# A change to a kernel

A Trainium2 kernel in raw Bass. Each change is traced through the code before it is run; then its result is given, and at the end why.

## The inputs

From the reference program:

~~~python
D_MODEL = 1024
BATCH = 1
SEQ = 512
DEPTH = 2
EPS = 1e-6
N_EVEN = (DEPTH + 1) // 2
N_ODD = DEPTH // 2
A_WIDTH = D_MODEL // 2
A_GROUPS = 8
CONV_A_WIDTH = 31
B_WIDTH = D_MODEL // 2
B_HEADS = 4
B_HEAD_DIM = B_WIDTH // B_HEADS
CHUNK = 128
EVEN_IN = 2 * A_WIDTH + 2 * B_WIDTH
EVEN_MIX = A_WIDTH + B_WIDTH
C_WIDTH = D_MODEL
CONV_C_WIDTH = 3
ODD_IN = 3 * C_WIDTH
PEER_HEADS = 8
N_KEYS = 128
N_EXPERTS = N_KEYS * N_KEYS
D_KEY = 256
D_KEY_HALF = D_KEY // 2
PEER_TOPK = 16
PEER_CHUNK = 128
kernel_name = "hybrid_conv_gmlp_shortconv_peer_adaln"
_drawn_inputs = setup_inputs
def setup_inputs(seed: int = 0) -> dict:
    key = jax.random.key(seed)
    ks = jax.random.split(key, 32)
    f32 = jnp.float32
    nrm = lambda k, shape, s: jax.random.normal(k, shape, f32) * s
    D = D_MODEL
    return {
        "x": nrm(ks[0], (BATCH, SEQ, D), 1.0),
        "c": nrm(ks[1], (BATCH, D), 1.0),
        "mod_w": nrm(ks[2], (DEPTH, D, 6 * D), 0.5 * D ** -0.5),
        "mod_b": nrm(ks[3], (DEPTH, 6 * D), 0.02),
        "norm1_g": 1.0 + nrm(ks[4], (DEPTH, D), 0.02),
        "norm2_g": 1.0 + nrm(ks[5], (DEPTH, D), 0.02),
        "ev_w_in": nrm(ks[6], (N_EVEN, D, EVEN_IN), D ** -0.5),
        "ev_conv_w": nrm(ks[7], (N_EVEN, CONV_A_WIDTH, A_WIDTH), CONV_A_WIDTH ** -0.5),
        "ev_conv_b": nrm(ks[8], (N_EVEN, A_WIDTH), 0.02),
        "ev_cln_g": 1.0 + nrm(ks[9], (N_EVEN, A_WIDTH), 0.02),
        "ev_cln_b": nrm(ks[10], (N_EVEN, A_WIDTH), 0.02),
        "ev_gln_g": 1.0 + nrm(ks[11], (N_EVEN, B_WIDTH), 0.02),
        "ev_gln_b": nrm(ks[12], (N_EVEN, B_WIDTH), 0.02),
        "ev_ws": nrm(ks[13], (N_EVEN, B_HEADS, CHUNK, CHUNK), CHUNK ** -0.5),
        "ev_bs": nrm(ks[14], (N_EVEN, B_HEADS, CHUNK), 0.02),
        "ev_w_out": nrm(ks[15], (N_EVEN, EVEN_MIX, D), EVEN_MIX ** -0.5),
        "od_w_in": nrm(ks[16], (N_ODD, D, ODD_IN), D ** -0.5),
        "od_conv_w": nrm(ks[17], (N_ODD, CONV_C_WIDTH, C_WIDTH), CONV_C_WIDTH ** -0.5),
        "od_w_out": nrm(ks[18], (N_ODD, C_WIDTH, D), C_WIDTH ** -0.5),
        "pk_wq": nrm(ks[19], (DEPTH, D, PEER_HEADS * D_KEY), D ** -0.5),
        "pk_subkeys": nrm(ks[20], (DEPTH, 2, N_KEYS, D_KEY_HALF), D_KEY_HALF ** -0.5),
        "pk_u": nrm(ks[21], (DEPTH, N_EXPERTS, D), D ** -0.5),
        "pk_v": nrm(ks[22], (DEPTH, N_EXPERTS, D), 1.0),
        "final_g": 1.0 + nrm(ks[23], (D,), 0.02),
    }
def setup_inputs(seed=0):
    import zlib
    import numpy as np
    out = dict(_drawn_inputs(seed))
    spreads = {}
    factors = {'ev_cln_g': 3.003,
     'ev_cln_b': 3.17,
     'ev_gln_g': 3.475,
     'ev_gln_b': 3.734,
     'ev_bs': 3.338,
     'final_g': 2.901}
    for name, (base, spread) in spreads.items():
        noise = np.random.default_rng([zlib.crc32(name.encode()), seed]).standard_normal(out[name].shape)
        drawn = base * np.exp(spread * noise) if base else spread * noise
        out[name] = __import__('jax').numpy.asarray(drawn.astype(out[name].dtype))
    for name, factor in factors.items():
        out[name] = (out[name] * factor).astype(out[name].dtype)
    return out
~~~

## The kernel

This version passes the check below. Parts that the changes do not touch are left out, as marked.

~~~python
from contextlib import ExitStack
import numpy as np
import concourse.bass as bass
from concourse import mybir
F32 = mybir.dt.float32
F32R = mybir.dt.float32r
BF16 = mybir.dt.bfloat16
U32 = mybir.dt.uint32
I32 = mybir.dt.int32
ALU = mybir.AluOpType
ACT = mybir.ActivationFunctionType
AX_X = mybir.AxisListType.X
P = 128
D = 1024
KC = D // P
T = 512
EPS = 1e-6
AC = 512 // P
TAPS = 31
HEADS = 8
TOPK = 16
NK = 128
TB = T // P
LOWEST = -3.0e38
MOD = 2 * 6 * KC
MOD_A = 2 * KC
MOD_G = KC
MOD_B = MOD_G + 2 * KC
MOD_C = MOD - MOD_A - MOD_B
MOD_A_RING = 12
MOD_B_RING = 4
MOD_G_LAG = 5
MOD_C_ROUNDS = MOD_C // 2
EV_IN, EV_OUT, OD_IN, OD_OUT = 16, KC, 3 * KC, KC
Q_TILES, EXPERT_TILES = 2 * HEADS, NK
BASE = {}
EVAC = {}
# ... lines 38 to 41 left out
    BASE[_name], EVAC[_name] = _g, _b
    _g += _n
    _b += _n * _banked
TILES = _g
RING = 4
assert all(b % RING == 0 for b in BASE.values())
TILES_PER_BLOCK = 12
GROUP = 8
HALF = 64
ROWS = [(a, TOPK // (a + 1)) for a in range(TOPK // 2)]
OFFS = np.cumsum([0] + [n for _, n in ROWS]).tolist()
NCAND = OFFS[-1] + TOPK // 2
COLS = {}
# ... lines 55 to 60 left out
NCOLS = _c
def build(nc, stream, mod_rows, x_in, c_in, cols_in, sk_in, ws_in, bs_in, out, act_dram, gate_dram):
    with ExitStack() as ctx:
        def sb(name, shape, dt=F32):
            return ctx.enter_context(nc.sbuf_tensor(name, shape, dt))
        def sem(name):
            return ctx.enter_context(nc.semaphore(name))
        ps = [ctx.enter_context(nc.psum_tensor(f"bank{i}", [P, 512], F32)) for i in range(8)]
# ... lines 69 to 113 left out
        root_t = sb("root_t", [P, 2 * TB])
        def part(at, *dims):
            n = int(np.prod(dims))
            v = shared[:, at:at + n]
            if len(dims) == 2:
                return v.rearrange("p (a b) -> p a b", a=dims[0])
            if len(dims) == 3:
                return v.rearrange("p (a b c) -> p a b c", a=dims[0], b=dims[1])
            return v
        sq = part(0, KC, T)
        mod_a_ring = part(KC * T, MOD_A_RING, D)
        PAD = TAPS - 1
# ... lines 126 to 138 left out
        y_slot = part(12416, 2, T)
        q = part(0, Q_TILES, T)
        work = part(0, 2 * HEADS, NK)
        work2 = part(2048, 2 * HEADS, NK)
        pick = part(4096, TOPK, NCAND)
        scores = part(8192, TB, 2 * HEADS, NK)
        gate_st = part(0, 2, NK, HALF)
        g_ring = part(0, RING, T)
        prod = part(2048, 2, T)
        mod_c_ring = part(4096, 2, D)
        mod_b_ring = [oh_j[:].rearrange("p a b c d -> p (a b c d)").bitcast(F32)[:, i * D:(i + 1) * D] for i in range(3)]
        mod_b_ring.append(oh_i[:].rearrange("p a b c -> p (a b c)").bitcast(F32))
        stat = act_ring
        ld = [sem(f"ld{i}") for i in range(RING)]
        act_st = [sem(f"act_st{i}") for i in range(RING)]
        act_ld = [sem(f"act_ld{i}") for i in range(RING)]
        g_ld = [sem(f"g_ld{i}") for i in range(RING)]
        mod_a_ld = [sem(f"mod_a_ld{i}") for i in range(MOD_A_RING)]
        mod_b_ld = [sem(f"mod_b_ld{i}") for i in range(MOD_B_RING)]
        mod_c_ld = [sem(f"mod_c_ld{i}") for i in range(2)]
        g_st = [sem(f"g_st{i}") for i in range(2)]
        names = ("mod_g_prod inputs late_inputs c_in consts ws_ready mod_a_done mod_b_done mod_c_done c_ready mod_ready hi_ready lo_ready tile_done evac hh_ready hl_ready "
                 "x_ready sq_ready ssum diag_ready inv_ready t_ready glu_done act_chain dve_chain pool_chain "
                 "tap conv_done ln_mm ln_sqd centred scaled ln_out v_tr v_tok_ready mixed mixed_read bout "
                 "top_step out_ready stored sc_mm sc_ev topk exp_in exp_out tr_mm tr_read "
                 "oh_ready g_mm g_ev p_ready ph_ready pl_ready z_free").split()
        S = {n: sem(n) for n in names}
        def col(name, i):
            return cols[:, COLS[name] + i:COLS[name] + i + 1]
        def modc(l, which, k):
            i = l * 6 * KC + which * KC + k
            return mod[:, i:i + 1]
        def glu_in(c, which):
            return (z, z_more)[c // 2][:, 2 * (c % 2) + which, :]
        def out_bank(k):
            return ps[(k + 5) % 8][:]
        block = ctx.enter_context(nc.Block())
        @block.sync
        def _(sp):
            sp.dma_start(c_row[:], c_in).then_inc(S["c_in"], 16)
            sp.dma_start(x[:], x_in).then_inc(S["inputs"], 16)
            for i in range(MOD_A):
                if i >= MOD_A_RING:
                    sp.wait_ge(S["mod_a_done"], i - MOD_A_RING + 1)
                sp.dma_start(mod_a_ring[:, i % MOD_A_RING, :], mod_rows[MOD_A_ORDER[i]]
                             ).then_inc(mod_a_ld[i % MOD_A_RING], 16)
            def load(grp, s):
                sp.wait_ge(S["hi_ready"], grp * RING + s - RING + 1)
                sp.wait_ge(S["lo_ready"], grp * RING + s - RING + 1)
                sp.dma_start(w_raw[:, s, :], stream[grp * RING + s]).then_inc(ld[s], 16)
            for s in range(RING):
                sp.dma_start(w_raw[:, s, :], stream[s]).then_inc(ld[s], 16)
            sp.dma_start(sk[:], sk_in).then_inc(S["late_inputs"], 16)
            sp.dma_start(ws[:], ws_in).then_inc(S["late_inputs"], 16)
            sp.dma_start(bs[:], bs_in).then_inc(S["late_inputs"], 16)
            def load_mod_b(m):
                s = m % MOD_B_RING
                if m >= MOD_B_RING:
                    sp.wait_ge(S["mod_b_done"], m - MOD_B_RING + 1)
                sp.dma_start(mod_b_ring[s], mod_rows[MOD_A + m]).then_inc(mod_b_ld[s], 16)
            for m in range(MOD_B_RING):
                load_mod_b(m)
            at = BASE["ev_out"] // RING + 1
            for g in range(RING, at * RING):
                load(g // RING, g % RING)
                m = g - MOD_G_LAG - 2
                if MOD_B_RING <= m < MOD_G + MOD_B_RING:
                    load_mod_b(m)
            for k in range(KC):
                load(at + k // RING, k % RING)
                for m in range(MOD_G + MOD_B_RING + 2 * k, MOD_G + MOD_B_RING + 2 * k + 2):
                    if m < MOD_B:
                        load_mod_b(m)
            at += KC // RING
            for l in range(2):
                first = BASE[f"v{l}"] // RING
                with sp.Fori(at, first) as i:
                    for s in range(RING):
                        load(i, s)
                def load_products(j4, s):
                    sp.dma_start(act_ring[:, s, :], act_dram[j4 * RING + s]).then_inc(act_ld[s], 16)
                    sp.dma_start(g_ring[:, s, :].rearrange("p (b t) -> p b t", t=HALF),
                                 gate_dram[:, :, j4 * RING + s, :].rearrange("b p t -> p b t")
                                 ).then_inc(g_ld[s], 16)
                for s in range(RING):
                    load(first, s)
                for r in range(2):
                    sp.wait_ge(g_st[r], 16 * ((l + 1) * T // HALF // 2 + 1))
                for s in range(RING):
                    sp.wait_ge(act_st[s], 16 * (l + 1) * EXPERT_TILES // RING)
                    load_products(0, s)
                def expert_loads(i):
                    for s in range(RING):
                        load(i + first, s)
                        sp.wait_ge(S["p_ready"], i * RING + (l * EXPERT_TILES + s - RING + 1))
                        load_products(i, s)
                rounds = 0
                if l == 0:
                    rounds = MOD_C_ROUNDS
                    for s in range(2):
                        sp.dma_start(mod_c_ring[:, s, :], mod_rows[MOD_A + MOD_B + s]).then_inc(mod_c_ld[s], 16)
                    with sp.Fori(1, rounds) as i:
                        expert_loads(i)
                        for s in range(2):
                            sp.wait_ge(S["mod_c_done"], i * 2 + s - 1)
                            sp.dma_start(mod_c_ring[:, s, :], mod_rows[i * 2 + (MOD_A + MOD_B + s)]
                                         ).then_inc(mod_c_ld[s], 16)
                with sp.Fori(max(rounds, 1), EXPERT_TILES // RING) as i:
                    expert_loads(i)
                at = first + EXPERT_TILES // RING
            for k in range(KC):
                sp.wait_ge(S["out_ready"], k + 1)
                sp.dma_start(out[:, k, :], sq[:, k, :]).then_inc(S["stored"], 16)
            sp.wait_ge(S["stored"], 16 * KC)
        @block.gpsimd
        def _(pool):
# ... lines 255 to 258 left out
            nc.gpsimd.affine_select(out=ident[:], in_=ident[:], compare_op=ALU.not_equal, fill=1.0, base=0,
                                    pattern=[[-1, P]], channel_multiplier=1).then_inc(S["consts"], 1)
            def make_lo(grp, s):
                pool.wait_ge(S["hi_ready"], grp * RING + s + 1)
                nc.gpsimd.tensor_tensor(w_lo[:, s % 2, :], w_raw[:, s, :], w_hi[:, s % 2, :].bitcast(F32),
                                        ALU.subtract).then_inc(S["lo_ready"], 1)
            for s in range(RING):
                make_lo(0, s)
            pool.wait_ge(S["late_inputs"], 16 * N_LATE_INPUTS)
            nc.gpsimd.affine_select(out=ws[:], in_=ws[:], compare_op=ALU.is_ge, fill=0.0, base=0,
                                    pattern=[[0, AC], [1, P]], channel_multiplier=-1).then_inc(S["ws_ready"], 1)
            mixer_out = BASE["ev_out"] // RING
            for g in range(RING, EV_IN):
                make_lo(g // RING, g % RING)
                m = g - MOD_G_LAG
                if 0 <= m < MOD_G:
                    tile = mod_b_ring[m % MOD_B_RING]
                    pool.wait_ge(mod_b_ld[m % MOD_B_RING], 16 * (m // MOD_B_RING + 1))
                    nc.gpsimd.tensor_tensor(tile, tile, c_row[:], ALU.mult).then_inc(S["mod_g_prod"], 1)
            for s in range(RING):
                if s == 2:
                    for c in range(AC):
                        pool.wait_ge(S["hh_ready"], KC + c + 1)
                        nc.gpsimd.tensor_tensor(h_lo[:, c, :], conv[:, c, :], h_hi[:, c, :].bitcast(F32), ALU.subtract
                                                ).then_inc(S["hl_ready"], 1)
                make_lo(mixer_out, s)
            with pool.Fori(mixer_out + 1, TILES // RING) as i:
# ... lines 286 to 288 left out
        def _(act):
            chain = [0]
            def link(ins):
                chain[0] += 1
                ins.then_inc(S["act_chain"], 1)
                act.wait_ge(S["act_chain"], chain[0])
            def make_hi(grp, s, first=False):
                grp, s = grp + s // RING, s % RING
                act.wait_ge(ld[s], grp * 16 + 16)
                if not first:
                    act.wait_ge(S["tile_done"], grp * RING + s - 1)
                nc.scalar.activation(w_hi[:, s % 2, :], w_raw[:, s, :], ACT.Copy).then_inc(S["hi_ready"], 1)
            def evacuate(grp, s, dst, func, bank, **kw):
                act.wait_ge(S["tile_done"], grp * RING + s + 1)
                nc.scalar.activation(dst, ps[bank][:], func, **kw).then_inc(S["evac"], 1)
            def step(g, dst, func, **kw):
                evacuate(g // RING, g % RING, dst, func, g % 2, **kw)
                make_hi(g // RING, g % RING + 2)
            def square(k):
                nc.scalar.activation(sq[:, k, :], x[:, k, :], ACT.Square).then_inc(S["sq_ready"], 1)
            def norm_act(n, shift):
                if n and n not in RESIDUAL:
                    for k in range(KC):
                        act.wait_ge(S["x_ready"], XR[n] - KC + k + 1)
                        square(k)
                if shift is None:
                    return
                for k in range(KC):
                    act.wait_ge(S["t_ready"], n * KC + k + 1)
                    nc.scalar.activation(h_hi[:, k, :], sq[:, k, :], ACT.Identity, bias=shift(k)
                                         ).then_inc(S["hh_ready"], 1)
            def ln_squares(m, src):
                for c in range(AC):
                    act.wait_ge(S["centred"], m * AC + c + 1)
                    nc.scalar.activation(ln_sq[m][:, c, :], src[:, c, :], ACT.Square).then_inc(S["ln_sqd"], 1)
            def residual_act(name, l):
                base, had = BASE[name], XR[{"ev_out": 0, "od_out": 2}[name]]
                for k in range(KC):
                    step(base + k, y_slot[:, k % 2, :], ACT.Identity, scale=modc(l, 2, k))
                    if k:
                        act.wait_ge(S["x_ready"], had + k)
                        square(k - 1)
                act.wait_ge(S["x_ready"], had + KC)
                square(KC - 1)
            def peer_act(l):
                base = BASE[f"q{l}"]
                for i in range(Q_TILES):
                    step(base + i, q[:, i, :], ACT.Copy)
                for grp in range(TB * 4):
                    act.wait_ge(S["sc_mm"], l * TB * 4 + grp + 1)
                    nc.scalar.copy(scores[:, grp // 4, 4 * (grp % 4):4 * (grp % 4) + 4, :],
                                   ps[2 + grp % 2][:].rearrange("p (a b) -> p a b", a=4)
                                   ).then_inc(S["sc_ev"], 1)
                first = BASE[f"u{l}"] // RING
                def expert_step(grp, s):
                    rounds = grp + l * EXPERT_TILES // RING
                    if not (isinstance(grp, int) and grp == 0 and l == 0):
                        act.wait_ge(act_st[s], rounds * 16)
                    evacuate(grp + first, s, act_ring[:, s, :], ACT.Gelu, s % 2)
                    make_hi(grp + first, s + 2)
                    act.wait_ge(S["evac"], EVAC[f"u{l}"] + grp * RING + s + 1)
                    act.dma_start(act_dram[grp * RING + s], act_ring[:, s, :]).then_inc(act_st[s], 16)
                per = TILES_PER_BLOCK // RING
                def block_steps(b, skip=0):
                    for r in range(skip, per):
                        if r == per - 1:
                            act.wait_ge(S["exp_in"], l * TB + b + 1)
                            nc.scalar.activation(gate[:], best_v[:], ACT.Exp).then_inc(S["exp_out"], 1)
                        for s in range(RING):
                            expert_step(b * per + r, s)
                for s in range(RING):
                    expert_step(0, s)
                block_steps(0, 1)
                with act.Fori(1, TB) as b:
                    block_steps(b)
                at = TB * per
                for s in range(RING):
                    expert_step(at, s)
                at += 1
                with act.Fori(0, TB) as b:
                    for half in range(2):
                        act.wait_ge(g_st[half], b * 16 + (l * TB + 1) * 16)
                        with act.Fori(0, HALF // GROUP // RING) as r:
                            for s in range(RING):
                                expert_step(b * 4 + half * 2 + r + at, s)
                                for w in range(2):
                                    act.wait_ge(S["g_mm"], b * 32 + r * 8 + (l * 2 * T // GROUP + half * 16 + 2 * s + w + 1))
                                    nc.scalar.copy(
                                        gate_st[:, half, :, bass.ds(r * (RING * GROUP) + (s * GROUP + 4 * w), 4)]
                                        .rearrange("p j t -> p t j"),
                                        ps[2 + w][:].rearrange("p (t j) -> p t j", t=4)).then_inc(S["g_ev"], 1)
                        act.wait_ge(S["g_ev"], b * 32 + (l * 2 * T // GROUP + half * 16 + 16 + 2))
                        act.dma_start(gate_dram[b * 2 + half], gate_st[:, half, :, :]).then_inc(g_st[half], 16)
                at += T // GROUP // RING
                with act.Fori(at, EXPERT_TILES // RING) as i:
                    for s in range(RING):
                        expert_step(i, s)
                first = BASE[f"v{l}"] // RING
                def prod_hi(grp, s, head=False):
                    grp, s = grp + s // RING, s % RING
                    act.wait_ge(S["p_ready"], grp * RING + (l * EXPERT_TILES + s + 1))
                    if not head:
                        act.wait_ge(S["tile_done"], (grp + first) * RING + s - 1)
                    nc.scalar.activation(h_hi[:, s % 2, :], prod[:, s % 2, :], ACT.Copy).then_inc(S["ph_ready"], 1)
                prod_hi(0, 0, True)
                last = EXPERT_TILES // RING - 1
                with act.Fori(0, last) as i:
                    for s in range(RING):
                        prod_hi(i, s + 1)
                        make_hi(i + first, s + 2)
                for s in range(RING):
                    if s < RING - 1:
                        prod_hi(last, s + 1)
                    if (last + first) * RING + s + 2 < TILES:
                        make_hi(last + first, s + 2)
            act.dma_start(cols[:], cols_in).then_inc(S["inputs"], 16)
            for half in range(2):
                act.sem_inc(g_st[half], 16)
            act.sem_inc(S["g_ev"], 2)
            act.wait_ge(S["c_in"], 16)
            nc.scalar.activation(c_row[:], c_row[:], ACT.Silu).then_inc(S["c_ready"], 1)
            act.wait_ge(S["inputs"], 16 * N_INPUTS)
            for k in range(KC):
                square(k)
            make_hi(0, 0, True)
            make_hi(0, 1, True)
            act.wait_ge(S["mod_ready"], 1)
            norm_act(0, lambda k: modc(0, 0, k))
            for g in range(EV_IN):
                c, which = g // 2, g % 2
                if c < AC:
                    step(g, glu_in(c, which), (ACT.Copy, ACT.Sigmoid)[which])
                elif g < 3 * AC:
                    step(g, v_c[:, g - 2 * AC, :], ACT.Gelu)
                else:
                    step(g, u_c[:, g - 3 * AC, :], ACT.Gelu)
                m = g - MOD_G_LAG
                if 0 <= m < MOD_G:
                    act.wait_ge(S["mod_g_prod"], m + 1)
                    tile = mod_b_ring[m % MOD_B_RING]
                    nc.scalar.activation(tile, tile, ACT.Copy, accum_out=mod[:, MOD_A + m:MOD_A + m + 1]
                                         ).then_inc(S["mod_b_done"], 1)
                if g == EV_IN - 2:
                    ln_squares(0, v_c)
# ... lines 433 to 444 left out
            for c in range(AC):
                nc.scalar.activation(h_hi[:, c, :], conv[:, c, :], ACT.Copy).then_inc(S["hh_ready"], 1)
            for c in range(AC):
                act.wait_ge(S["bout"], c + 1)
                nc.scalar.activation(h_hi[:, AC + c, :], u_c[:, c, :], ACT.Copy).then_inc(S["hh_ready"], 1)
            act.wait_ge(S["mod_ready"], 2)
            residual_act("ev_out", 0)
            norm_act(1, lambda k: modc(0, 3, k))
# ... lines 453 to 461 left out
            for c in range(KC):
                act.wait_ge(S["z_free"], c + 1)
                nc.scalar.activation(h_hi[:, c, :], y_c[:, c, :], ACT.Copy).then_inc(S["hh_ready"], 1)
            residual_act("od_out", 1)
            norm_act(3, lambda k: modc(1, 3, k))
# ... lines 467 to 469 left out
        def _(dve):
            chain = [0]
            def link(ins, plus=0):
                chain[0] += 1
                ins.then_inc(S["dve_chain"], 1)
                dve.wait_ge(S["dve_chain"], plus + chain[0])
            V = nc.vector
            def take_diagonal(m, bank, width):
                for b in range(TB):
                    ins = V.scalar_tensor_tensor(out=stat[:, 2 + m, b * P:(b + 1) * P],
                                                 in0=ps[bank][:, b * P:(b + 1) * P], scalar=1.0 / width, in1=ident[:],
                                                 op0=ALU.mult, op1=ALU.mult,
                                                 accum_out=var_c[:, m * TB + b:m * TB + b + 1])
                return ins
# ... lines 484 to 498 left out
            def norm_root(n):
                dve.wait_ge(S["ssum"], n + 1)
                link(take_diagonal(0, 5, D))
                inverse_roots(1)
            def norm_dve(n, gain_col, shift):
# ... lines 504 to 506 left out
                for k in range(KC + 2):
                    if k < KC and n:
                        V.scalar_tensor_tensor(out=sq[:, k, :], in0=x[:, k, :], scalar=gain_col(k),
                                               in1=ps[5][:], op0=ALU.mult, op1=ALU.mult
                                               ).then_inc(S["t_ready"] if shift else S["out_ready"], 1)
                    if k >= 2 and shift:
                        c = k - 2
                        dve.wait_ge(S["hh_ready"], HR[n] + c + 1)
                        V.scalar_tensor_tensor(out=h_lo[:, c, :], in0=sq[:, c, :], scalar=shift(c),
                                               in1=h_hi[:, c, :].bitcast(F32), op0=ALU.add, op1=ALU.subtract
                                               ).then_inc(S["hl_ready"], 1)
            def ln_centre(m, src):
                dve.wait_ge(S["ln_mm"], 2 * m + 1)
                link(V.tensor_scalar(stat[:, m, :], ps[ln_bank[m]][:], 1.0 / (AC * P), None, ALU.mult))
                for c in range(AC):
                    V.tensor_tensor(src[:, c, :], src[:, c, :], stat[:, m, :], ALU.subtract
                                    ).then_inc(S["centred"], 1)
            def ln_scale(m, src, gain_name):
                dve.wait_ge(S["inv_ready"], ROOTS_BEFORE[1] - 2 + m + 1)
                for c in range(AC):
                    V.scalar_tensor_tensor(out=src[:, c, :], in0=src[:, c, :], scalar=col(gain_name, c),
                                           in1=ps[ln_bank[m]][:], op0=ALU.mult, op1=ALU.mult
                                           ).then_inc(S["scaled"], 1)
            def mod_row_sum(w, dst):
                return V.scalar_tensor_tensor(out=w, in0=w, scalar=1.0, in1=c_row[:], op0=ALU.mult, op1=ALU.mult,
                                              accum_out=dst)
            def mod_b(m):
                s = m % MOD_B_RING
                dve.wait_ge(mod_b_ld[s], 16 * (m // MOD_B_RING + 1))
                mod_row_sum(mod_b_ring[s], mod[:, MOD_A + m:MOD_A + m + 1]).then_inc(S["mod_b_done"], 1)
            def residual_dve(name):
                for k in range(KC):
                    if name == "ev_out":
                        mod_b(MOD_G + 2 * k)
                        mod_b(MOD_G + 2 * k + 1)
                    dve.wait_ge(S["evac"], EVAC[name] + k + 1)
                    V.tensor_tensor(x[:, k, :], x[:, k, :], y_slot[:, k % 2, :], ALU.add).then_inc(S["x_ready"], 1)
            def peer_dve(l):
                LINKS = 20
# ... lines 546 to 548 left out
                    def chained(ins):
                        link(ins, plus)
                    def then_top(ins):
                        link(ins, plus)
                        dve.sem_inc(S["top_step"], 1)
# ... lines 554 to 629 left out
                def one_hots(r, s, head):
                    if not head:
                        dve.wait_ge(S["g_mm"], r * 4 + (2 * (groups + s) - 2))
                    V.tensor_tensor(oh_i[:, s, :, :], iota_bf[:].unsqueeze(1).to_broadcast([P, GROUP, NK]),
                                    i_t[:, bass.ds(r * (2 * GROUP) + s * GROUP, GROUP)].unsqueeze(2)
                                    .to_broadcast([P, GROUP, NK]), ALU.is_equal)
                    for n in range(GROUP):
                        t = bass.ds(r * (2 * GROUP) + (s * GROUP + n), 1)
                        for w in range(3):
                            ins = V.tensor_scalar(oh_j[:, s, n, w, :], iota_bf[:], j_t[:, t], gate_t[:, w, t],
                                                  ALU.is_equal, ALU.mult)
                    ins.then_inc(S["oh_ready"], 1)
# ... lines 642 to 647 left out
                def gated(grp, s, head=False):
                    grp, s = grp + s // RING, s % RING
                    dve.wait_ge(act_ld[s], grp * 16 + (l * EXPERT_TILES // RING + 1) * 16)
                    dve.wait_ge(g_ld[s], grp * 16 + (l * EXPERT_TILES // RING + 1) * 16)
                    if not head:
                        dve.wait_ge(S["pl_ready"], grp * RING + (l * EXPERT_TILES + s - 1))
                    V.tensor_tensor(prod[:, s % 2, :], act_ring[:, s, :], g_ring[:, s, :], ALU.mult
                                    ).then_inc(S["p_ready"], 1)
                def prod_lo(grp, s):
                    dve.wait_ge(S["ph_ready"], grp * RING + (l * EXPERT_TILES + s + 1))
                    V.tensor_tensor(h_lo[:, s % 2, :], prod[:, s % 2, :], h_hi[:, s % 2, :].bitcast(F32),
                                    ALU.subtract).then_inc(S["pl_ready"], 1)
                gated(0, 0, True)
                gated(0, 1, True)
                last = EXPERT_TILES // RING - 1
                def products(i):
                    for s in range(RING):
                        prod_lo(i, s)
                        gated(i, s + 2)
                rounds = 0
                if l == 0:
                    rounds = MOD_C_ROUNDS
                    with dve.Fori(0, rounds) as i:
                        products(i)
                        for s in range(2):
                            dve.wait_ge(mod_c_ld[s], i * 16 + 16)
                            mod_row_sum(mod_c_ring[:, s, :], mod[:, bass.ds(i * 2 + (MOD - MOD_C + s), 1)]
                                        ).then_inc(S["mod_c_done"], 1)
                with dve.Fori(rounds, last) as i:
                    products(i)
                if l == 0:
                    dve.wait_ge(S["mod_c_done"], MOD_C)
                    add_bias(MOD_A + MOD_B, MOD_C, mod[:, MOD_A + MOD_B:MOD])
                    norm_gain(2)
                    norm_gain(3).then_inc(S["mod_ready"], 1)
                    dve.wait_ge(S["mod_ready"], 4)
                for s in range(RING):
                    prod_lo(last, s)
                    if s < 2:
                        gated(last, s + 2)
                dve.wait_ge(S["tile_done"], first + EXPERT_TILES)
                for k in range(KC):
                    ins = V.scalar_tensor_tensor(out=x[:, k, :], in0=out_bank(k), scalar=modc(l, 5, k), in1=x[:, k, :],
                                                 op0=ALU.mult, op1=ALU.add)
                    ins.then_inc(S["x_ready"], 1)
            def add_bias(at, n, src):
                link(V.tensor_tensor(mod[:, at:at + n], src, cols[:, COLS["mod_b"] + at:COLS["mod_b"] + at + n],
                                     ALU.add))
            def norm_gain(n):
                l, which = n // 2, n % 2
                at = l * 6 * KC + (1 + 3 * which) * KC
                name = COLS[("norm1_g", "norm2_g")[which]] + l * KC
                return V.scalar_tensor_tensor(out=gain[:, n, :], in0=mod[:, at:at + KC], scalar=1.0,
                                              in1=cols[:, name:name + KC], op0=ALU.add, op1=ALU.mult)
            def mod_a(i):
                m = MOD_A_ORDER[i]
                dve.wait_ge(mod_a_ld[i % MOD_A_RING], 16 * (i // MOD_A_RING + 1))
                mod_row_sum(mod_a_ring[:, i % MOD_A_RING, :], mod[:, m:m + 1]).then_inc(S["mod_a_done"], 1)
            dve.wait_ge(S["consts"], 1)
            V.tensor_copy(iota_bf[:], iota_i[:])
            V.tensor_copy(iota_f[:], iota_i[:])
            dve.wait_ge(S["inputs"], 16 * N_INPUTS)
            dve.wait_ge(S["c_ready"], 1)
            for i in range(KC):
                mod_a(i)
            norm_root(0)
            dve.wait_ge(S["mod_a_done"], KC)
            add_bias(KC, KC, mod[:, KC:2 * KC])
            link(norm_gain(0))
# ... lines 717 to 721 left out
            for i in range(KC + 1, 2 * KC):
                mod_a(i)
            dve.wait_ge(S["mod_a_done"], MOD_A)
            add_bias(0, KC, mod[:, 0:KC])
            dve.sem_inc(S["mod_ready"], 1)
            norm_dve(0, None, lambda k: modc(0, 0, k))
            dve.wait_ge(S["hl_ready"], KC)
            link(V.memset(a_pad[:, :, 0:PAD], 0.0))
            def convolve(c):
                dve.wait_ge(S["evac"], 2 * c + 2)
                V.tensor_tensor(a_pad[:, c, PAD:PAD + T], glu_in(c, 0), glu_in(c, 1), ALU.mult
                                ).then_inc(S["glu_done"], 1)
# ... lines 734 to 759 left out
            ln_scale(1, conv, "cln_g")
            dve.wait_ge(S["mod_b_done"], MOD_G)
            add_bias(MOD_A, MOD_G, mod[:, MOD_A:MOD_A + MOD_G])
            dve.sem_inc(S["mod_ready"], 1)
            dve.wait_ge(S["ws_ready"], 1)
            for c in range(AC):
                dve.wait_ge(S["mixed"], c + 1)
# ... lines 767 to 770 left out
                V.tensor_tensor(u_c[:, c, :], u_c[:, c, :], z[:, c % 2, :], ALU.mult).then_inc(S["bout"], 1)
            dve.wait_ge(S["hl_ready"], KC + AC)
            for c in range(AC, KC):
                dve.wait_ge(S["hh_ready"], KC + c + 1)
                V.tensor_tensor(h_lo[:, c, :], u_c[:, c - AC, :], h_hi[:, c, :].bitcast(F32), ALU.subtract
                                ).then_inc(S["hl_ready"], 1)
            residual_dve("ev_out")
            dve.wait_ge(S["mod_b_done"], MOD_B)
            add_bias(MOD_A + MOD_G, MOD_B - MOD_G, mod[:, MOD_A + MOD_G:MOD_A + MOD_B])
            norm_gain(1).then_inc(S["mod_ready"], 1)
            dve.wait_ge(S["mod_ready"], 3)
            norm_dve(1, lambda k: gain[:, 1, k:k + 1], lambda k: modc(0, 3, k))
            peer_dve(0)
            norm_dve(2, lambda k: gain[:, 2, k:k + 1], lambda k: modc(1, 0, k))
            dve.wait_ge(S["hl_ready"], HR[2] + KC)
            link(V.memset(m_pad[:, :, 0:2], 0.0))
            for c in range(KC):
                m = c % 2
                dve.wait_ge(S["evac"], EVAC["od_in"] + 3 * c + 3)
                link(V.tensor_tensor(m_pad[:, m, 2:2 + T], zc[:, 0, :], zc[:, 1, :], ALU.mult))
                link(V.tensor_scalar(y_c[:, c, :], m_pad[:, m, 0:T], col("od_conv_w", 3 * c), None, ALU.mult))
# ... lines 792 to 797 left out
            for c in range(KC):
                dve.wait_ge(S["hh_ready"], 3 * KC + KC + c + 1)
                V.tensor_tensor(h_lo[:, c, :], y_c[:, c, :], h_hi[:, c, :].bitcast(F32), ALU.subtract
                                ).then_inc(S["hl_ready"], 1)
            residual_dve("od_out")
            norm_dve(3, lambda k: gain[:, 3, k:k + 1], lambda k: modc(1, 3, k))
# ... lines 804 to 806 left out
        def _(pe):
            MM = nc.tensor.matmul
            def operands_ready(grp, s):
                pe.wait_ge(S["hi_ready"], grp * RING + s + 1)
                pe.wait_ge(S["lo_ready"], grp * RING + s + 1)
            def project(grp, s, banked, operand=None):
                operands_ready(grp, s)
                if banked is not None:
                    pe.wait_ge(S["evac"], banked - 1)
                o = ps[s % 2][:]
                for k in range(KC):
                    hi = w_hi[:, s % 2, k * P:(k + 1) * P]
                    lo = w_lo[:, s % 2, k * P:(k + 1) * P]
                    if operand is not None:
                        pe.wait_ge(S["hh_ready"], operand * KC + k + 1)
                    MM(o, hi, h_hi[:, k, :], start=(k == 0), stop=False)
                    MM(o, lo, h_hi[:, k, :], start=False, stop=False)
                    if operand is not None:
                        pe.wait_ge(S["hl_ready"], operand * KC + k + 1)
                    ins = MM(o, hi, h_lo[:, k, :], start=False, stop=(k == KC - 1))
                ins.then_inc(S["tile_done"], 1)
            def projections(name, n, operand):
                g, b = BASE[name] // RING, EVAC[name]
                for s in range(RING):
                    project(g, s, None if b + s < 2 else b + s, operand if s == 0 else None)
                with pe.Fori(1, n // RING) as i:
                    for s in range(RING):
                        project(i + g, s, i * RING + (b + s))
            def projections_and_squares(name, operand, n):
                g, b = BASE[name] // RING, EVAC[name]
                for k in range(KC + 2):
                    if k < KC:
                        project(g + k // RING, k % RING, b + k, operand if k == 0 else None)
                    if k >= 2:
                        square_sum(n, k - 2)
            def square_sum(n, k):
                pe.wait_ge(S["sq_ready"], n * KC + k + 1)
                ins = MM(ps[5][:], ones[:], sq[:, k, :], start=(k == 0), stop=(k == KC - 1))
                if k == KC - 1:
                    ins.then_inc(S["ssum"], 1)
                    spread_roots(ROOTS_BEFORE[n], 5)
            def spread_roots(done, bank, m=0):
                pe.wait_ge(S["diag_ready"], done + 1)
                for b in range(TB):
                    ins = MM(ps[bank][:, b * P:(b + 1) * P], ones[:], stat[:, m, b * P:(b + 1) * P],
                             start=True, stop=True)
                ins.then_inc(S["inv_ready"], 1)
            def sum_squares(n):
                for k in range(KC):
                    square_sum(n, k)
            def ln_sum(m, src, ready, had):
                for c in range(AC):
                    pe.wait_ge(ready, had + c + 1)
                    ins = MM(ps[ln_bank[m]][:], ones[:], src[:, c, :], start=(c == 0), stop=(c == AC - 1))
                ins.then_inc(S["ln_mm"], 1)
            def peer_pe(l):
                projections(f"q{l}", Q_TILES, 2 + 3 * l)
                pe.wait_ge(S["evac"], EVAC[f"u{l}"])
                for grp in range(TB * 4):
                    b = grp // 4
# ... lines 867 to 875 left out
                with pe.Fori(0, TB) as b:
# ... lines 877 to 882 left out
                    nc.tensor.transpose(ps[4][:, 2 * P:3 * P], gate[:].rearrange("p h k -> p (h k)"), ident[:]
                                        ).then_inc(S["tr_mm"], 1)
                at = TB * per
                for s in range(RING):
                    project(at + first, s, banked + at * RING + s)
                at += 1
                groups = l * T // GROUP
                with pe.Fori(0, T // GROUP // RING) as r:
                    for s in range(RING):
                        project(r + (at + first), s, r * RING + (banked + at * RING + s))
                        pe.wait_ge(S["oh_ready"], r * RING + (groups + s + 1))
                        for w in range(2):
# ... lines 895 to 898 left out
                                             oh_j[:, s % 2, 4 * w + n, p3, :], start=(p3 == 0), stop=(p3 == 2))
                            ins.then_inc(S["g_mm"], 1)
                at += T // GROUP // RING
                with pe.Fori(0, EXPERT_TILES // RING - at) as i:
                    for s in range(RING):
                        project(i + (at + first), s, i * RING + (banked + at * RING + s))
                first = BASE[f"v{l}"] // RING
                pe.wait_ge(S["g_ev"], (l + 1) * 2 * T // GROUP + 2)
                pe.wait_ge(S["evac"], banked + EXPERT_TILES - 1)
                def accumulate(grp, s, start, stop):
                    operands_ready(grp + first, s)
                    pe.wait_ge(S["ph_ready"], grp * RING + (l * EXPERT_TILES + s + 1))
                    pe.wait_ge(S["pl_ready"], grp * RING + (l * EXPERT_TILES + s + 1))
                    for k in range(KC):
                        hi = w_hi[:, s % 2, k * P:(k + 1) * P]
                        lo = w_lo[:, s % 2, k * P:(k + 1) * P]
                        if start and k == 4:
                            pe.wait_ge(S["evac"], banked + EXPERT_TILES)
                        MM(out_bank(k), hi, h_hi[:, s % 2, :], start=start, stop=False)
                        MM(out_bank(k), hi, h_lo[:, s % 2, :], start=False, stop=False)
                        ins = MM(out_bank(k), lo, h_hi[:, s % 2, :], start=False, stop=stop)
                    ins.then_inc(S["tile_done"], 1)
                last = EXPERT_TILES // RING - 1
                for s in range(RING):
                    accumulate(0, s, s == 0, False)
                with pe.Fori(1, last) as i:
                    for s in range(RING):
                        accumulate(i, s, False, False)
                for s in range(RING):
                    accumulate(last, s, False, s == RING - 1)
            pe.wait_ge(S["inputs"], 16 * N_INPUTS)
            pe.wait_ge(S["consts"], 1)
            sum_squares(0)
            for g in range(EV_IN):
                project(g // RING, g % RING, None if g < 2 else g, 0 if g == 0 else None)
                if g == 3 * AC:
                    ln_sum(0, v_c, S["evac"], 2 * AC)
            ln_sum(0, ln_sq[0], S["ln_sqd"], 0)
            ln_sum(1, conv, S["conv_done"], 0)
            ln_sum(1, ln_sq[1], S["ln_sqd"], AC)
            for m in range(2):
                spread_roots(ROOTS_BEFORE[1] - 2 + m, ln_bank[m], m)
            for c in range(AC):
# ... lines 942 to 947 left out
                ins.then_inc(S["v_tr"], 1)
            pe.wait_ge(S["ws_ready"], 1)
            for c in range(AC):
                pe.wait_ge(S["v_tok_ready"], c + 1)
# ... lines 952 to 964 left out
N_INPUTS = 2
N_LATE_INPUTS = 3
MOD_A_ORDER = list(range(KC, 2 * KC)) + list(range(KC))
ROOTS_BEFORE = (0, 3, 4, 5, 6)
RESIDUAL = (1, 3)
XR = [0, KC, 2 * KC, 3 * KC, 4 * KC]
HR = [0, 2 * KC, 3 * KC, 5 * KC, 6 * KC]
def kernel(**inputs):
    import concourse.bacc as bacc
    from concourse.bass_utils import run_bass_kernel_spmd
    a = {n: np.asarray(v) for n, v in inputs.items()}
    def tiles(w, order=None):
        t = w.reshape(KC, P, -1, P).transpose(2, 1, 0, 3)
        return t if order is None else t[order]
# ... lines 979 to 991 left out
    at = 0
# ... lines 993 to 997 left out
    def columns(v):
        return v.reshape(-1, P).T
# ... lines 1000 to 1017 left out
    args = {n: nc.dram_tensor(n, v.shape, mybir.dt.from_np(v.dtype), kind="ExternalInput").ap()
            for n, v in arrays.items()}
    out = nc.dram_tensor("out", [P, KC, T], F32, kind="ExternalOutput").ap()
    act_dram = nc.dram_tensor("act_dram", [EXPERT_TILES, P, T], F32).ap()
    gate_dram = nc.dram_tensor("gate_dram", [T // HALF, P, NK, HALF], F32).ap()
# ... lines 1023 to 1027 left out
~~~

## The check

Each version is built for the chip and then run in the instruction-level simulator with its race detector on. The run must end, and the outputs must be finite and agree with the reference within bounds. A version can fail by a data race, a semaphore race, a deadlock, NaN or inf, wrong values, a read of memory that it has not written, or a refusal by the build. The simulator fills memory that was never written with NaN and refuses most reads of bytes that still belong to an earlier tile. The race detector takes semaphore waits and drains, with what follows from them, as order. Queue order serves between TensorE's matmuls and transposes, except in the row-tile case below; on another engine it does not order a compute instruction's write after an earlier compute instruction's read, whatever the distance. It also counts as data races, when nothing orders them, two engines on one PSUM bank and 32-partition quadrant, reads included; two matmuls from different row tiles of one tiling mode into one bank and quadrant; and two Pool instructions in which different Q7 cores both read or both write the same 16 partitions, the cores being counted from each operand's start partition. A wait on an engine's compute instruction covers its earlier compute instructions. Most reads of SBUF or PSUM bytes last written under another tensor's name are refused, padding included.

## Change 1, to the kernel above

~~~diff
--- before.py
+++ after.py
@@ -157,7 +157,7 @@
         mod_b_ld = [sem(f"mod_b_ld{i}") for i in range(MOD_B_RING)]
         mod_c_ld = [sem(f"mod_c_ld{i}") for i in range(2)]
         g_st = [sem(f"g_st{i}") for i in range(2)]
-        names = ("mod_g_prod inputs late_inputs c_in consts ws_ready mod_a_done mod_b_done mod_c_done c_ready mod_ready hi_ready lo_ready tile_done evac hh_ready hl_ready "
+        names = ("mod_g_prod inputs late_inputs c_in consts ws_ready mod_a_done mod_b_done mod_c_done c_ready mod_ready hi_ready lo_ready tile_done bank_done evac hh_ready hl_ready "
                  "x_ready sq_ready ssum diag_ready inv_ready t_ready glu_done act_chain dve_chain pool_chain "
                  "tap conv_done ln_mm ln_sqd centred scaled ln_out v_tr v_tok_ready mixed mixed_read bout "
                  "top_step out_ready stored sc_mm sc_ev topk exp_in exp_out tr_mm tr_read "
@@ -220,13 +220,15 @@
                     sp.dma_start(g_ring[:, s, :].rearrange("p (b t) -> p b t", t=HALF),
                                  gate_dram[:, :, j4 * RING + s, :].rearrange("b p t -> p b t")
                                  ).then_inc(g_ld[s], 16)
-                for s in range(RING):
+                for s in range(2):
                     load(first, s)
                 for r in range(2):
                     sp.wait_ge(g_st[r], 16 * ((l + 1) * T // HALF // 2 + 1))
                 for s in range(RING):
                     sp.wait_ge(act_st[s], 16 * (l + 1) * EXPERT_TILES // RING)
                     load_products(0, s)
+                    if s < 2:
+                        load(first, s + 2)
                 def expert_loads(i):
                     for s in range(RING):
                         load(i + first, s)
@@ -340,10 +342,12 @@
                                    ps[2 + grp % 2][:].rearrange("p (a b) -> p a b", a=4)
                                    ).then_inc(S["sc_ev"], 1)
                 first = BASE[f"u{l}"] // RING
-                def expert_step(grp, s):
+                def expert_step(grp, s, before=None):
                     rounds = grp + l * EXPERT_TILES // RING
                     if not (isinstance(grp, int) and grp == 0 and l == 0):
                         act.wait_ge(act_st[s], rounds * 16)
+                    if before:
+                        before()
                     evacuate(grp + first, s, act_ring[:, s, :], ACT.Gelu, s % 2)
                     make_hi(grp + first, s + 2)
                     act.wait_ge(S["evac"], EVAC[f"u{l}"] + grp * RING + s + 1)
@@ -380,7 +384,7 @@
                         act.wait_ge(S["g_ev"], b * 32 + (l * 2 * T // GROUP + half * 16 + 16 + 2))
                         act.dma_start(gate_dram[b * 2 + half], gate_st[:, half, :, :]).then_inc(g_st[half], 16)
                 at += T // GROUP // RING
-                with act.Fori(at, EXPERT_TILES // RING) as i:
+                with act.Fori(at, EXPERT_TILES // RING - 1) as i:
                     for s in range(RING):
                         expert_step(i, s)
                 first = BASE[f"v{l}"] // RING
@@ -390,8 +394,12 @@
                     if not head:
                         act.wait_ge(S["tile_done"], (grp + first) * RING + s - 1)
                     nc.scalar.activation(h_hi[:, s % 2, :], prod[:, s % 2, :], ACT.Copy).then_inc(S["ph_ready"], 1)
-                prod_hi(0, 0, True)
+                def first_prod_hi():
+                    act.wait_ge(S["tile_done"], BASE[f"v{l}"])
+                    prod_hi(0, 0, True)
                 last = EXPERT_TILES // RING - 1
+                for s in range(RING):
+                    expert_step(last, s, first_prod_hi if s == RING - 1 else None)
                 with act.Fori(0, last) as i:
                     for s in range(RING):
                         prod_hi(i, s + 1)
@@ -685,8 +693,11 @@
                     prod_lo(last, s)
                     if s < 2:
                         gated(last, s + 2)
-                dve.wait_ge(S["tile_done"], first + EXPERT_TILES)
                 for k in range(KC):
+                    if k < KC - 1:
+                        dve.wait_ge(S["bank_done"], l * (KC - 1) + k + 1)
+                    else:
+                        dve.wait_ge(S["tile_done"], first + EXPERT_TILES)
                     ins = V.scalar_tensor_tensor(out=x[:, k, :], in0=out_bank(k), scalar=modc(l, 5, k), in1=x[:, k, :],
                                                  op0=ALU.mult, op1=ALU.add)
                     ins.then_inc(S["x_ready"], 1)
@@ -917,6 +928,8 @@
                         MM(out_bank(k), hi, h_hi[:, s % 2, :], start=start, stop=False)
                         MM(out_bank(k), hi, h_lo[:, s % 2, :], start=False, stop=False)
                         ins = MM(out_bank(k), lo, h_hi[:, s % 2, :], start=False, stop=stop)
+                        if stop and k < KC - 1:
+                            ins.then_inc(S["bank_done"], 1)
                     ins.then_inc(S["tile_done"], 1)
                 last = EXPERT_TILES // RING - 1
                 for s in range(RING):
~~~

### Trace

1. The hunks in order.
   - `names` gains `bank_done`.
   - SP: tiles 2 and 3 of `load(first, s)` move behind `load_products(0, 0)` and `(0, 1)`. This touches `w_raw`, `ld`, `act_st`, `act_ring`, `g_ring`.
   - ACT: `expert_step` gains a `before` hook, run after the `act_st` wait.
   - ACT: the last u loop ends one round earlier.
   - ACT: `first_prod_hi` (a `tile_done` wait, then `prod_hi(0, 0, True)`) is hooked into the last u step of a static round `last`.
   - DVE: one `tile_done` wait becomes seven `bank_done` waits plus `tile_done` for k = 7.
   - PE: the stop matmuls of banks k = 0..6 increment `bank_done`.

2. Round counts on ACT. `at` = 4·3 + 1 + 16 = 29, so the loop now runs rounds 29 and 30, and the static round is `last` = 31. The total is still 32 rounds of 4. In the static round `rounds` = 31 + 32l, so the wait is `act_st[s]` ≥ 16·(31 + 32l), the previous store of that slot. Nothing is skipped or doubled.

3. Does the hook write `h_hi[:, 0, :]` while u matmuls read it? It first waits `tile_done` ≥ `BASE["v{l}"]`, which counts every u tile. PE increments on the last matmul of each tile and completes in order, so the readers are finished. DVE's `prod_lo(0, 0)` overwrites `h_lo[:, 0, :]` only after `ph_ready`, so it inherits that order.

4. Can that `tile_done` value be reached before the u127 evacuation? `project` for u127 waits `evac` up to u125, which is step s = 1. Its `hi_ready` comes from `make_hi(last + first, 3)`, also in s = 1, and Pool makes the low part after that. ACT has passed all of these by s = 3.

5. Can `p_ready` ≥ 128l + 1 be reached? `gated(0, 0)` needs `act_ld[0]` and `g_ld[0]`. SP first does `load(first, 0)` and `load(first, 1)`, waiting for the high and low parts of u124 and u125, both made without step 3. The `g_st` waits concern stores issued before round 29. Next, `act_st[0]` ≥ 16·32(l + 1) is the store from the static round's s = 0, already issued by ACT. `load_products(0, 0)` therefore goes out with no need of s = 3. Some lines of `peer_dve` before `gated` are left out; the printed ones do not wait on the u127 evacuation.

6. The moved loads on SP. `load(first, 2)` waits for the parts of u126; `make_hi(…, 2)` sits in s = 0, ahead of the store that SP has just awaited. `load(first, 3)` waits for u127's parts, converted in s = 1. Then SP waits `act_st[2]`, stored in s = 2, and `act_st[3]`, stored after the hook. Who needs v2 or v3 before the hook ends? ACT's `make_hi` in s = 2 and s = 3 takes v0 and v1, both loaded first; v2 is taken in the following loop. `w_raw` slots keep the same guards, and each `ld[s]` still has one transfer in flight at a time. That side gives no cycle.

7. PE now may start `accumulate(0, 0)` while ACT has yet to read bank 1. It waits `evac` ≥ `banked` + 127, meaning u126 (bank 0) is evacuated. `out_bank(0..3)` is banks 5, 6, 7, 0; k = 4 is bank 1, and `if start and k == 4` waits for `banked + EXPERT_TILES`. Does ACT's evacuation depend on PE past k = 3? The hook needs only `tile_done` = `BASE[v]` and `p_ready`; the evacuation follows. `make_hi` for v1 waits `tile_done` ≥ `BASE[v]`, already true. Banks 2 and 3 were drained under the `g_ev` wait. Neither a bank conflict nor a cycle appears.

8. Does `act_ring` or the shared area clash? `load_products(0, s)` overwrites a slot only after its own store completes. `g_ring` at 0..2047 and `prod` at 2048..3071 lie over `gate_st`, whose stores SP awaited; `prod`'s DVE write follows `g_ld`. ACT's early read of `prod[:, 0]` waits `p_ready`, and `gated(0, 2)` overwrites it only after `pl_ready`, itself after `ph_ready`.

9. `bank_done` arithmetic. Only `accumulate(last, 3, …)` has `stop=True`, giving 7 increments per layer. DVE waits 1..7 for l = 0 and 8..14 for l = 1. The increment hangs on the third, final matmul of bank k, so reading it says that bank is complete. PE then writes bank k + 1 onward, a different physical bank; k = 7 (bank 4) waits `tile_done`. One producer increments monotonically, so no semaphore race arises. The k = 7 instruction carries only `tile_done`. The count stays near 110 semaphores, below the 256 on the core, of which some are reserved.

10. The earlier `x_ready` frees ACT to square early. For l = 0, ACT's final `make_hi` waits `tile_done` = `BASE[v]` + 128, so its squares start after all PE work. For l = 1 that `make_hi` is cut by `< TILES`, so squares can run while PE is on later banks. `square(k)` writes `sq` at 0..4095, over `g_ring` and `prod`. PE does not read either; DVE's `gated` and `prod_lo` precede the x updates and are covered by `x_ready`. ACT's own `prod_hi` reads reach it back through `ph_ready` → DVE → `x_ready`. `mod_c_ring` starts at 4096 and is l = 0 only.

11. After that, PE's `square_sum` writes bank 5 = `out_bank(0)`. Its `sq_ready` follows `x_ready` for k = 0, so DVE has read bank 5, and DVE may be reading only banks 6 onward. The next overwrites of `h_hi` and `h_lo` come after `t_ready` or later DVE work, which sits behind DVE's k = 7 `tile_done` wait. `stat` writes follow `ssum`. All closed by printed waits.

12. Weighing. No step reached a fault. The riskiest new access is the early write of `h_hi[:, 0, :]` ahead of the u127 evacuation, closed by `act.wait_ge(S["tile_done"], BASE[f"v{l}"])`, with bank 1 protected by the k == 4 `evac` wait. What remains is the unseen part of `peer_dve` and the norm code. The forecast is that the version passes.

Verdict before the run: it passes the check (chance of passing: 92 in 100).

### Result

The version deadlocked.

~~~text
DeadlockException: Deadlock detected!
simulate(): machine quiescent with 7 timeline(s) still parked — deadlock:
  Core 0: ACT waits for PE, PE waits for ACT.
  The program has branches, so an instruction said to be still to come may never run.
  Core 0: ACT is stuck at I-2110 (Activation, kernel.py:305): tile_done (Sem149) is 166 and must be >= 293. PE I-8147 (Matmult, kernel.py:837) adds 1 on each pass of its loop, and PE is stuck in that loop at I-8182; 67 more instructions would add to it.
  Core 0: PE is stuck at I-8182 (EventSemaphore, just before kernel.py:833): hi_ready (Sem147) is 166 and must be >= 167. ACT I-2113 (Activation, kernel.py:302) would add 1, but comes 2 instructions after I-2110, where ACT is stuck; 109 more instructions would add to it.
  Core 0: PL is stuck at I-808 (TensorTensor, kernel.py:265): hi_ready (Sem147) is 166 and must be >= 167. ACT I-2113 (Activation, kernel.py:302) would add 1, but comes 2 instructions after I-2110, where ACT is stuck; 109 more instructions would add to it.
  Core 0: DVE is stuck at I-5058 (EventSemaphore, just before kernel.py:662): act_ld0 (Sem108) is 0 and must be >= 16. SP I-255 (DMACopy, kernel.py:219) would add 16, but SP is stuck at it; 4 more instructions would add to it.
  Core 0: SP is stuck at I-255 (DMACopy, kernel.py:219): act_st0 (Sem104) is 496 and must be >= 512. ACT I-2115 (DMACopy, kernel.py:354) would add 16, but comes 3 instructions after I-2110, where ACT is stuck; 11 more instructions would add to it.
~~~

## Trying a fix

ACT waits in `evacuate` for `tile_done` 293, while PE and Pool need `hi_ready` 167 for the low and high parts of u126. The u0 tiles run from 40 to 167, so u124 should need 165. The new static round calls `expert_step(last, s)` after `first = BASE[f"v{l}"] // RING`. `expert_step` reads `first` from the enclosing function when called, so it sees v's 42, not u's 10: (31 + 42)·4 + 0 + 1 = 293. `make_hi`, two instructions later, would give 167, and the store after it would lift `act_st[0]` from 496 to 512 for SP. The fault is the static round's place after the rebinding. The repair must keep u's base through that round and v's base for the following loops. Moving the one assignment serves both `evacuate` and `make_hi`. `first_prod_hi` uses `BASE` itself, and its head call never reads `first`. The printed PE code rebinds after its last u call.

~~~diff
--- before.py
+++ after.py
@@ -388,5 +388,4 @@
                     for s in range(RING):
                         expert_step(i, s)
-                first = BASE[f"v{l}"] // RING
                 def prod_hi(grp, s, head=False):
                     grp, s = grp + s // RING, s % RING
@@ -401,4 +400,5 @@
                 for s in range(RING):
                     expert_step(last, s, first_prod_hi if s == RING - 1 else None)
+                first = BASE[f"v{l}"] // RING
                 with act.Fori(0, last) as i:
                     for s in range(RING):
~~~

The static round now waits for 165 to 168 in layer 0 and converts u126, u127, v0 and v1; the later loops still see v's base. No count or space changes. The new exposure is everything the deadlock hid: the hook's wait on `p_ready`, the moved SP loads, and DVE's bank-by-bank reads. Their printed waits close without a cycle, and each bank is read after its last matmul. Left-out lines keep some doubt, but a pass is likely. Chance of passing: 90 in 100.

The patched version passed the check.

The pass confirms that the static round needed the u base, and that nothing hidden behind the deadlock fails the check; the patched version was not run on a chip. The patch cures the fault: it moves one build-time assignment and adds no wait. It gives up nothing of the change. The moved SP loads, the hook and the `bank_done` waits passed together, so none of them is tested alone.

## Why change 1 failed

The deciding rule is Python's late binding of closure variables, seen in the code: a nested function reads an enclosing variable at the call. Before the change every `expert_step` call was traced ahead of the assignment of the v base, which kept the u waits right. A chip would hang too: the emitted waits form the cycle, and the hang page of the Trainium skill lists unsatisfiable semaphore waits as a cause (not run).

The trace in hindsight. Step 2 went wrong. It counted rounds and the `act_st[s]` wait for the static round, then concluded "Nothing is skipped or doubled" without evaluating `evacuate(grp + first, s, ...)`. The unchanged context line `first = BASE[f"v{l}"] // RING` is printed between the shortened loop and the new `expert_step(last, ...)` calls.

Steps 4, 5 and 6 repeat the error: "ACT has passed all of these by s = 3", "already issued by ACT", and the claim that `make_hi(…, 2)` in s = 0 serves u126. ACT never gets beyond the wait of s = 0. The `make_hi` calls that step 4 and step 6 give to u127, v0 and v1 are also misnamed: with the v base of layer 0 the four calls wait for the tiles 294 to 297, not for 166 to 169. In step 7, "Neither a bank conflict nor a cycle appears" is false about the cycle, and so is "already true" for the `make_hi` of v1: with the v base that call waits `tile_done` ≥ (31 + 42 + 1)·4 = 296 in layer 0, not 168. Both hold for the patched version.

Step 12 puts what remains of the risk in unseen code, while the fault is in printed lines. The `bank_done` arithmetic of step 9 stands; its semaphore count does not, since the printed lists give 93 rather than about 110, which changes nothing.

To carry over. When a change adds or moves a call of a nested Python helper, or moves a reassignment of a variable that the helper reads, so that the call comes on the other side of the reassignment, evaluate the helper's waits with the value held at the new call place, as numbers.
